# A change to a kernel

A Trainium2 kernel in raw Bass. Each change is traced through the code before it is run; then its result is given, and at the end why.

## The inputs

From the reference program:

~~~python
D_MODEL = 1024
BATCH = 1
SEQ = 512
DEPTH = 1
GRID_W = 64
CTX_LEN = 256
N_MOD = 6
RMS_EPS = 1e-6
NEG_INF = -1e30
NA_HEADS = 8
NA_HEAD_DIM = 64
NA_WIDTH = NA_HEADS * NA_HEAD_DIM
NA_WIN_R = 8
NA_WIN_C = 16
SC_WIDTH = 512
CONV_W = 3
GLA_HEADS = 4
GLA_KEY_WIDTH = D_MODEL // 2
GLA_VAL_WIDTH = D_MODEL
GLA_DK = GLA_KEY_WIDTH // GLA_HEADS
GLA_DV = GLA_VAL_WIDTH // GLA_HEADS
GLA_GATE_RANK = 16
GLA_GATE_TAU = 16.0
GLA_CHUNK = 64
N_BRANCH = 3
N_EXPERTS = 64
N_EXPERT_GROUPS = 8
TOPK_GROUPS = 4
TOP_K = 8
EXPERT_FF = 256
ROUTED_SCALE = 2.5
MOE_BLOCK = 256
KV_COLS = (NA_WIDTH, NA_WIDTH, GLA_KEY_WIDTH, GLA_VAL_WIDTH, 2 * GLA_GATE_RANK)
LAT_COLS = (NA_WIDTH, SC_WIDTH, SC_WIDTH, SC_WIDTH, GLA_KEY_WIDTH, GLA_VAL_WIDTH, N_BRANCH * D_MODEL)
IN_COLS = KV_COLS + LAT_COLS
N_KV = sum(KV_COLS)
N_IN = sum(IN_COLS)
COL_NAMES = ('k_na', 'v_na', 'k_gla', 'v_gla', 'gate_gla', 'q_na', 'b_sc', 'c_sc', 'x_sc', 'q_gla', 'r_gla', 'merge')
~~~

The reference program's inputs, by name, type and shape:

~~~text
x: float32 [1, 512, 1024]
c: float32 [1, 1024]
ctx: float32 [1, 256, 1024]
c_ctx: float32 [1024]
w_mod: float32 [1, 1024, 6144]
b_mod: float32 [1, 6144]
g_norm1: float32 [1, 1024]
g_norm2: float32 [1, 1024]
w_in: float32 [1, 1024, 9248]
na_rpb: float32 [1, 8, 15, 31]
w_branch_na: float32 [1, 512, 1024]
conv_w: float32 [1, 3, 512]
w_branch_sc: float32 [1, 512, 1024]
gla_gate_w: float32 [1, 2, 16, 512]
gla_gate_b: float32 [1, 2, 512]
gla_norm_g: float32 [1, 256]
w_branch_gla: float32 [1, 1024, 1024]
w_out: float32 [1, 1024, 1024]
w_router: float32 [1, 1024, 64]
b_router: float32 [1, 64]
w_exp_gate: float32 [1, 64, 1024, 256]
w_exp_up: float32 [1, 64, 1024, 256]
w_exp_down: float32 [1, 64, 256, 1024]
w_sh_gate: float32 [1, 1024, 256]
w_sh_up: float32 [1, 1024, 256]
w_sh_down: float32 [1, 256, 1024]
g_final: float32 [1024]
~~~

## The kernel

This version passes the check below. Parts that the changes do not touch are left out, as marked.

~~~python
from contextlib import ExitStack
import numpy as np
import concourse.bass as bass
from concourse import mybir
P = 128
D = 1024
KD = D // P
SEQ = 512
CTX = 256
TOK = SEQ + CTX
TT = SEQ // P
TC = CTX // P
# ... lines 13 to 16 left out
GL_H, GL_DK, GL_DV = 4, 128, 256
RANK = 16
TAU = 16.0
NE, NG, TOPG, TOPK, FF = 64, 8, 4, 8, 256
ROUTED_SCALE = 2.5
EPS = 1e-6
NEG = -1e30
ROUND = 2.0 ** 23
PEEL = 3
PAD = 65536.0
NBLK = (SEQ * TOPK + NE * (P - 1)) // P
NBLK += NBLK % 2
RPB_T = RPB_R * RPB_C
F = mybir.dt.float32
R = mybir.dt.float32r
I32 = mybir.dt.int32
U32 = mybir.dt.uint32
# ... lines 34 to 41 left out
class Chain:
    def __init__(self, sem):
        self.sem, self.n = sem, 0
    def __call__(self, eng, ins):
        self.n += 1
        ins.then_inc(self.sem, 1)
        eng.wait_ge(self.sem, self.n)
def plan_tiles():
    halves, chunks, tiles = [], {}, []
    counts = {"A": 0, "D": 0}
    def chunk(name, weight, col, outs, rows=2):
        first = len(halves)
# ... lines 54 to 56 left out
        for n, (kind, t) in enumerate(outs):
# ... lines 58 to 82 left out
    for j in range(2):
        for br, (weight, rows) in enumerate((("w_branch_na", 1), ("w_branch_sc", 1), ("w_branch_gla", 2))):
# ... lines 85 to 90 left out
    for i, name in enumerate(("sh2", "sc2", "gt2")):
        for j in range(2):
            chunk(("row", name, j), "w_mod", (3 + i) * D + 512 * j, row)
    chunk(("sh",), "w_sh", 0, tok)
    chunk(("down",), "w_sh_down", 0, [("down", t) for t in range(2 * TT)], 1)
# ... lines 96 to 102 stand in the diff
               "w_branch_gla": w_branch_gla[0], "w_out": w_out[0]}
    def at(name, shape, kb, dt=F):
        return nc.alloc_sbuf_tensor_at(name, shape, dt, offset=BASE + int(kb * KB))
    def sem(name):
        return es.enter_context(nc.semaphore(name))
# ... lines 108 to 112 left out
    def dram(name, shape, dt=F):
        return nc.dram_tensor(name, shape, dt, kind="Internal").ap()
    with es:
        PS = es.enter_context(nc.psum_tensor("PS", [P, 8, 512], F))
        fence = es.enter_context(nc.sbuf_tensor("fence", [P, 4], F))
        ident = at("ident", [P, P], 0)
        tri = at("tri", [P, 3, P], 0.5)
        namask = at("namask", [P, GRID], 2, I32)
# ... lines 121 to 142 left out
        landed = [sem(f"weights_landed{i}") for i in range(NRAW)]
        hi_done, lo_done, used = sem("hi_done"), sem("lo_done"), sem("half_used")
        tile_done = sem("tile_done")
        emptied = {"A": sem("emptied_by_act"), "D": sem("emptied_by_dve")}
        dch, ach = Chain(sem("dve_chain")), Chain(sem("act_chain"))
        pch = Chain(sem("pool_chain"))
# ... lines 149 to 153 left out
        for ch in CH.values():
# ... lines 155 to 157 left out
            freed[ch["last"]] = (tile_done, ch["tiles"][-1]["n"] + 1)
        splits_a, splits_d = [0], [0]
        nloads = [0]
        def load_to(eng, upto):
            while nloads[0] <= min(upto, len(HALVES) - 1):
# ... lines 163 to 172 left out
                elif w == "w_sh_down":
                    eng.dma_start(dst.rearrange("p (k h) n -> p k (h n)", h=2),
                                  w_sh_down[0].rearrange("(k p) n -> p k n", p=P)).then_inc(landed[i % NRAW], 16)
# ... lines 176 to 186 left out
        def split_lo(dve, upto):
            while splits_d[0] <= min(upto, len(HALVES) - 1):
                i = splits_d[0]
                splits_d[0] += 1
                dve.wait_ge(hi_done, i + 1)
                dve.tensor_tensor(wlo[:, i % NSPLIT], raw[:, i % NRAW], whi[:, i % NSPLIT].bitcast(F), ALU.subtract)\
                   .then_inc(lo_done, 1)
        def mm3(pe, o, ahi, alo, bhi, blo, start, stop):
# ... lines 195 to 203 stand in the diff
                    if first and tile["n"] >= 8:
                        before = TILES[tile["n"] - 8]
                        pe.wait_ge(emptied[before["who"]], before["nth"])
                    kind, t = tile["kind"], tile["t"]
                    bank = PS[:, tile["bank"], :]
                    ahi, alo = acts(kind)
                    if kind == "down":
                        for k in range(2):
                            lhs = slice((t // 2) * P, (t // 2 + 1) * P)
                            w = 2 * k + t % 2
                            mm = mm3(pe, bank, ahi[:, k, lhs], alo[:, k, lhs], whi[:, s, w], wlo[:, s, w], k == 0, k == 1)
                        mm.then_inc(tile_done, 1)
                        continue
                    for k in range(4):
                        kk = k + 4 * (i - ch["first"])
                        st, sp = first and k == 0, last and k == 3
                        if kind in ("tok", "tokc", "y"):
                            lhs = slice(t * P, (t + 1) * P)
                            mm = mm3(pe, bank, ahi[:, kk, lhs], alo[:, kk, lhs], whi[:, s, k], wlo[:, s, k], st, sp)
                        elif kind == "row":
                            mm = mm3(pe, bank, ahi[:, kk], alo[:, kk], whi[:, s, k], wlo[:, s, k], st, sp)
                        else:
                            o = bank[:, 0:CTX] if kind == "featc" else bank
                            cols = slice(t * P, (t + 1) * P)
                            mm = mm3(pe, o, whi[:, s, k, cols], wlo[:, s, k, cols], ahi[:, kk], alo[:, kk], st, sp)
                    if last:
                        mm.then_inc(tile_done, 1)
                if not last:
                    mm.then_inc(used, 1)
# ... lines 233 to 247 left out
                o = dst(tile["kind"], tile["t"])
# ... lines 249 to 261 left out
        cpy = sem("rpb_padded")
# ... lines 263 to 266 left out
        zero_done = sem("zeros")
        rpb_rep = dram("rpb_rep", [NA_H, GRID, RPB_T])
        LAST1 = CH[("mod", 3)]["last"]
        with nc.Block() as block:
            @block.sync
            def _(sp):
                sp.dma_start(ccol[:, 0, :], c[0].rearrange("(k p) -> p k", p=P), allow_slow_non_contiguous=True).then_inc(c_in, 16)
                sp.dma_start(ccol[:, 1, :], c_ctx.rearrange("(k p) -> p k", p=P), allow_slow_non_contiguous=True).then_inc(c_in, 16)
                load_to(sp, 2)
                sp.dma_start(brow[:, :], bass.AP(tensor=b_mod.tensor, offset=0, ap=[[0, P], [1, 2 * D]])).then_inc(b_in, 16)
                sp.dma_start(g1c[:, :], g_norm1[0].rearrange("(k p) -> p k", p=P), allow_slow_non_contiguous=True).then_inc(b_in, 16)
                load_to(sp, LAST1 + 3)
            @block.gpsimd
            def _(pool):
                pool.dma_start(ident[:, :], k_ident).then_inc(consts, 16)
                pool.dma_start(tri[:, :, :], k_tri.rearrange("m p t -> p m t")).then_inc(consts, 16)
                pool.dma_start(namask[:, :], k_mask).then_inc(consts, 16)
# ... lines 284 to 309 left out
            def _(dve):
# ... lines 311 to 315 left out
                dve.tensor_scalar(ssum[:, 0:TT + TC], ssum[:, 0:TT + TC], 1.0 / D, EPS, ALU.mult, ALU.add).then_inc(ms_done, 1)
# ... lines 317 to 320 left out
                for j in range(4):
# ... lines 322 to 324 left out
                    cols = slice(512 * j, 512 * j + 512)
                    dve.tensor_tensor(mrow[:, cols], PS[:, tile["bank"], :], brow[:, cols], ALU.add).then_inc(emptied["D"], 1)
# ... lines 327 to 329 left out
                dve.tensor_scalar(scale1[:, :, :], modc[:, KD:, :], 1.0, None, ALU.add).then_inc(modc_done, 1)
# ... lines 331 to 333 left out
                for k in range(KD):
# ... lines 335 to 344 left out
                    dve.tensor_tensor(hT_lo[:, k, :], hf[:, k % 2, 0:SEQ], hT_hi[:, k, :].bitcast(F), ALU.subtract).then_inc(hlo_done, 1)
                    dve.tensor_tensor(hc_lo[:, k, :], hf[:, k % 2, SEQ:], hc_hi[:, k, :].bitcast(F), ALU.subtract).then_inc(hlo_done, 1)
# ... lines 347 to 367 left out
        def acts(kind):
# ... lines 369 to 380 left out
        turned, turn_hi, turn_lo = sem("turned"), sem("turn_hi"), sem("turn_lo")
# ... lines 382 to 408 left out
        with nc.Block() as block:
# ... lines 410 to 482 left out
            def _(pe):
# ... lines 484 to 487 left out
                def score(i):
# ... lines 489 to 520 left out
        if dump == "na":
            return finish(nc, out, es, sem, onaT_hi, onaT_lo)
# ... lines 523 to 540 left out
        with nc.Block() as block:
# ... lines 542 to 557 left out
            def _(dve):
# ... lines 559 to 569 left out
                dve.tensor_tensor(wg_lo[:, :, :], wgp[:, :, :], wg_hi[:, :, :].bitcast(F), ALU.subtract).then_inc(wg_done, 1)
# ... lines 571 to 596 left out
        (logit_done, absd, expd, lnd, gdone, cumd, dsub, kexp, kfd, qfd, smidd, kT_done, kT_out, atd, atm, od, oout, ud, sdone) = (
            esem("gl_" + n) for n in "logit abs exp ln gate cum diff decays kf qf smid kT kT_out attn attn_out o o_out update state".split())
# ... lines 599 to 602 left out
        for j in range(TC + TT):
            for d in range(2):
                kind, t = order[d][j]
                lat = kind == "l"
                units.append(dict(d=d, j=j, lat=lat, t=t, tok=(0 if lat else SEQ) + t * P, vt=t if lat else TT + t,
                                  add=lat and t in seen, last=j == TC + TT - 1, nlat=sum(u["lat"] for u in units),
# ... lines 609 to 612 left out
        with nc.Block() as block:
# ... lines 614 to 640 left out
            def _(dve):
                dve.memset(one, 1.0).then_inc(absd, 1)
                for u, un in enumerate(units):
# ... lines 644 to 647 left out
                    dve.scalar_tensor_tensor(out=lgate[:, :], in0=PS[:, 0, :], scalar=0.0, in1=tneg[:, :],
                                             op0=ALU.min, op1=ALU.subtract).then_inc(gdone, 1)
# ... lines 650 to 659 left out
                    dve.tensor_tensor(eq[:, :, :], cum, edges[:, d, :, 0:1].to_broadcast([P, GL_H, P]), ALU.subtract).then_inc(dsub, 1)
                    dve.wait_ge(kexp, 3 * u + 3)
                    dve.tensor_tensor(ek[:, :, :], kgl[:, :, un["tok"]:un["tok"] + P], ek[:, :, :], ALU.mult).then_inc(kfd, 1)
                    if un["lat"]:
# ... lines 664 to 669 left out
                        dve.tensor_tensor(attn[:, :, :], PS[:, 2, :].rearrange("p (h t) -> p h t", h=GL_H),
                                          tri[:, d:d + 1, :].to_broadcast([P, GL_H, P]), ALU.mult).then_inc(atm, 1)
                    if un["lat"]:
                        dve.wait_ge(od, un["nlat"] + 1)
                        o = PS[:, 4:6, :].rearrange("p b n -> p (b n)")
                        if un["add"]:
                            dve.tensor_tensor(ogl[:, t, :], ogl[:, t, :], o, ALU.add).then_inc(oout, 1)
# ... lines 677 to 743 left out
        if dump == "gla":
            return finish(nc, out, es, sem, ogl)
# ... lines 746 to 755 left out
        gn_in, cw_in, osq, oms, opow, onrm, srd, srm, u0, ud2, cvd, bsd, bhi = (
            esem(n) for n in "gn_in cw_in o_squares o_ms o_rstd o_normed silu_r gated u_edges u_done conv b_times sc_hi".split())
        LAST5 = CH[("b",)]["last"]
        with nc.Block() as block:
            @block.sync
            def _(sp):
                sp.dma_start(gnr[:, :], bass.AP(tensor=gla_norm_g.tensor, offset=0, ap=[[0, P], [1, GL_DV]])).then_inc(gn_in, 16)
# ... lines 763 to 794 left out
            def _(dve):
                dve.wait_ge(osq, 1)
                dve.tensor_scalar(ssum[:, 0:16], ssum[:, 0:16], 1.0 / GL_DV, EPS, ALU.mult, ALU.add).then_inc(oms, 1)
# ... lines 798 to 834 left out
                for tile in CH[("b",)]["tiles"]:
# ... lines 836 to 839 left out
                    dve.tensor_tensor(oscT_lo[:, m, :], bsc[:, m % 2, :], oscT_hi[:, m, :].bitcast(F), ALU.subtract).then_inc(emptied["D"], 1)
# ... lines 841 to 854 left out
        ymul, yhi = sem("y_times"), sem("y_hi")
# ... lines 856 to 858 left out
        with nc.Block() as block:
# ... lines 860 to 867 left out
            def _(act):
                for n, (j, br) in enumerate(jb):
                    split_hi(act, CH[("gate", j, br)]["last"] + 2)
                    for tile in CH[("gate", j, br)]["tiles"]:
# ... lines 872 to 874 left out
                        act.activation(sgate[:, tile["t"], :], PS[:, tile["bank"], :], ACT.Sigmoid).then_inc(emptied["A"], 1)
# ... lines 876 to 881 left out
            def _(dve):
                for n, (j, br) in enumerate(jb):
                    split_lo(dve, CH[("gate", j, br)]["last"] + 2)
                    split_lo(dve, CH[("br", j, br)]["last"] + 2)
                    for tile in CH[("br", j, br)]["tiles"]:
# ... lines 887 to 891 left out
                        else:
                            dch(dve, dve.tensor_tensor(sgate[:, m, :], PS[:, tile["bank"], :], sgate[:, m, :], ALU.mult))
                            dve.tensor_tensor(yacc[:, m, :], yacc[:, m, :], sgate[:, m, :], ALU.add).then_inc(emptied["D"], 1)
                    dve.wait_ge(emptied["D"], CH[("br", j, br)]["tiles"][-1]["nth"])
                    if br == 2:
                        for m in range(4):
                            dve.wait_ge(yhi, 4 * j + m + 1)
                            ins = dve.tensor_tensor(yT_lo[:, 4 * j + m, :], yacc[:, m, :], yT_hi[:, 4 * j + m, :].bitcast(F), ALU.subtract)
                        dch(dve, ins)
            @block.tensor
            def _(pe):
                for j, br in jb:
                    project(pe, ("gate", j, br), acts)
                    project(pe, ("br", j, br), lambda kind: branch[kind])
        early.close()
        if dump == "y":
            return finish(nc, out, es, sem, yT_hi)
# ... lines 909 to 912 left out
        sh2 = at("sh2", [P, D], 108)
        sc2 = at("sc2", [P, D], 112)
        bm4 = at("bm4", [P, 4, D], 116)
        g2r = at("g2r", [P, D], 132)
# ... lines 917 to 925 stand in the diff
        h2_out, rt_done = sem("h2_out"), sem("router")
        h2_dram = dram("h2_dram", [SEQ, D])
        LASTM = CH[("out", 1)]["last"]
        with nc.Block() as block:
            @block.sync
            def _(sp):
                sp.dma_start(x1[:, :, :], x[0].rearrange("(t p) d -> p t d", p=P)).then_inc(rows_in, 16)
                sp.dma_start(bm4[:, :, :], bass.AP(tensor=b_mod.tensor, offset=2 * D, ap=[[0, P], [D, 4], [1, D]])).then_inc(rows_in, 16)
                load_to(sp, CH[("row", "gt2", 1)]["last"] + 3)
            @block.gpsimd
            def _(pool):
                pool.dma_start(g2r[:, :], bass.AP(tensor=g_norm2.tensor, offset=0, ap=[[0, P], [1, D]])).then_inc(cpy, 16)
# ... lines 938 to 952 left out
            def _(dve):
# ... lines 954 to 956 left out
                def rows(n, idx, dst):
                    for j in range(2):
# ... lines 959 to 961 left out
                        dve.tensor_tensor(dst[:, 512 * j:512 * j + 512], PS[:, tile["bank"], :], bm4[:, idx, 512 * j:512 * j + 512],
                                          ALU.add).then_inc(emptied["D"], 1)
                    dve.wait_ge(emptied["D"], tile["nth"])
                rows("gt1", 0, gt1)
                for j in range(2):
                    split_lo(dve, CH[("out", j)]["last"] + 2)
                    for tile in CH[("out", j)]["tiles"]:
# ... lines 969 to 974 left out
                        dve.tensor_tensor(o, o, ptmp[:, t % 2, :], ALU.add).then_inc(x1d, 1)
                dve.wait_ge(sqd2, 1)
                dve.tensor_scalar(ssum[:, 0:TT], ssum[:, 0:TT], 1.0 / D, EPS, ALU.mult, ALU.add).then_inc(ms2, 1)
# ... lines 978 to 981 left out
                dch(dve, dve.scalar_tensor_tensor(out=sc2[:, :], in0=sc2[:, :], scalar=1.0, in1=g2r[:, :], op0=ALU.add, op1=ALU.mult))
                dve.wait_ge(pw2, 1)
                for t in range(TT):
                    dch(dve, dve.scalar_tensor_tensor(out=h2[:, t, :], in0=x1[:, t, :], scalar=rstd[:, t:t + 1], in1=sc2[:, :],
                                                      op0=ALU.mult, op1=ALU.mult))
                    dve.tensor_tensor(h2[:, t, :], h2[:, t, :], sh2[:, :], ALU.add).then_inc(h2d, 1)
            @block.tensor
            def _(pe):
                pe.wait_ge(cs2, 1)
                cs = lambda kind: (csel_hi, csel_lo)
                for j in range(2):
                    project(pe, ("row", "gt1", j), cs)
                for j in range(2):
                    project(pe, ("out", j), lambda kind: (yT_hi, yT_lo))
                for n in ("sh2", "sc2", "gt2"):
                    for j in range(2):
                        project(pe, ("row", n, j), cs)
# ... lines 999 to 1012 stand in the diff
        sT_hi = at("sT_hi", [P, 2, SEQ], 112, R)
# ... lines 1014 to 1032 stand in the diff
        turn_banks = [b for b in range(4)]
# ... lines 1034 to 1072 stand in the diff
                    act.activation(sgl[:, tile["t"], :], PS[:, tile["bank"], 0:FF], ACT.Silu).then_inc(sgd, 1)
                turn_out_hi(act, sT_hi, 2, [B_T2, B_RT])
            @block.vector
            def _(dve):
                dve.wait_ge(wrd, 1)
# ... lines 1078 to 1085 stand in the diff
                dch(dve, ins)
                dch(dve, dve.tensor_tensor(gs[:, :, :], g8[:, :, :, 0], g8[:, :, :, 1], ALU.add))
                for t in range(TT):
                    ins = dve.max(gtop[:, t, :], gs[:, t, :])
                dch(dve, ins)
                dch(dve, dve.tensor_tensor(gmask[:, :, :], gs[:, :, :], gtop[:, :, TOPG - 1:TOPG].to_broadcast([P, TT, NG]), ALU.is_ge))
                gm = gmask[:, :, :, None].to_broadcast([P, TT, NG, NE // NG])
                r4 = lambda a: a[:, :, :].rearrange("p t (g e) -> p t g e", g=NG)
                dch(dve, dve.tensor_tensor(r4(selm), r4(sel), gm, ALU.mult))
                dch(dve, dve.tensor_scalar(gmask[:, :, :], gmask[:, :, :], 1.0, -NEG, ALU.subtract, ALU.mult))
                dch(dve, dve.tensor_tensor(r4(selm), r4(selm), gm, ALU.add))
                for t in range(TT):
                    ins = dve.max(top8[:, t, :], selm[:, t, :])
                dch(dve, ins)
                for t in range(TT):
                    ins = dve.match_replace(rep[:, t, :], top8[:, t, :], selm[:, t, :], -3e38)
# ... lines 1102 to 1108 stand in the diff
                                                  in1=wsum[:, :, None].to_broadcast([P, TT, NE]), op0=ALU.mult, op1=ALU.mult))
                dve.wait_ge(rank_done, 1)
                dch(dve, dve.tensor_copy(cnt[:, :], PS[:, B_CT, 0:NE]))
                dch(dve, dve.tensor_scalar(nbl[:, :], cnt[:, :], 0.0, None, ALU.is_gt))
                for m in range(1, TT):
                    dch(dve, dve.scalar_tensor_tensor(out=nbl[:, :], in0=cnt[:, :], scalar=float(m * P), in1=nbl[:, :],
                                                      op0=ALU.is_gt, op1=ALU.add))
                dch(dve, dve.tensor_tensor_scan(bend[:, :], ones[:, 0:NE], nbl[:, :], 0.0, ALU.mult, ALU.add))
                dch(dve, dve.tensor_tensor(bst[:, :], bend[:, :], nbl[:, :], ALU.subtract))
                dve.scalar_tensor_tensor(out=vpos[:, :, :], in0=bst[:, None, :].to_broadcast([P, TT, NE]), scalar=float(P),
                                         in1=PS[:, B_RK, 0:TT * NE].rearrange("p (t e) -> p t e", t=TT),
                                         op0=ALU.mult, op1=ALU.add).then_inc(rank_read, 1)
                dve.wait_ge(rank_read, 1)
                dch(dve, dve.scalar_tensor_tensor(out=vpos[:, :, :], in0=vpos[:, :, :], scalar=1.0, in1=chosen[:, :, :],
                                                  op0=ALU.add, op1=ALU.mult))
# ... lines 1124 to 1135 stand in the diff
                    dch(dve, dve.tensor_tensor(eqk[:, :, :], eqk[:, :, :], gw[:, t:t + 1, :].to_broadcast([P, TOPK, NE]), ALU.mult))
                    dch(dve, dve.tensor_reduce(wk[:, t, :], eqk[:, :, :], AX.X, ALU.add))
                for tile in sh_tiles:
                    dve.wait_ge(sgd, tile["t"] + 1)
                    dve.tensor_tensor(shid[:, tile["t"], :], PS[:, tile["bank"], FF:], sgl[:, tile["t"], :], ALU.mult).then_inc(emptied["D"], 1)
                split_lo(dve, len(HALVES))
                turn_out_lo(dve, sT_lo, sT_hi, 2, [B_T2, B_RT])
                for tile in CH[("down",)]["tiles"]:
                    dve.wait_ge(tile_done, tile["n"] + 1)
                    t, h = divmod(tile["t"], 2)
                    dve.tensor_copy(shacc[:, t, 512 * h:512 * h + 512], PS[:, tile["bank"], :]).then_inc(emptied["D"], 1)
            @block.tensor
            def _(pe):
# ... lines 1149 to 1161 stand in the diff
                    for j in range(t + 1):
                        pe.matmul(PS[:, B_RK, t * NE:(t + 1) * NE], tri[:, 2, :] if j == t else ones[:, :], chosen[:, j, :],
                                  start=(j == 0), stop=(j == t))
# ... lines 1165 to 1170 stand in the diff
                project(pe, ("down",), lambda kind: (sT_hi, sT_lo))
        mhi = at("mhi", [P, 6, 2048], 104, R)
        mlo = at("mlo", [P, 6, 2048], 152, R)
        wraw = at("wraw", [P, 6, 2048], 152)
        xg = at("xg", [P, 2, D], 12)
        xT_hi = at("xT_hi", [P, 2, KD, P], 20, R)
        xT_lo = at("xT_lo", [P, 2, KD, P], 28, R)
        mhid = at("mhid", [P, 2, FF], 36)
        hT2_hi = at("hT2_hi", [P, 2, 2, P], 38, R)
# ... lines 1180 to 1196 stand in the diff
        MAXP = NBLK // 2
        MINP = SEQ * TOPK // P // 2
        def steps(eng, body, last):
            n_pairs = eng.value_load(blkint[0:1, 1:2], min_val=MINP - PEEL, max_val=MAXP - PEEL) + PEEL
# ... lines 1201 to 1209 left out
        def block_of(i, u, back, k):
            b = i * 2 + (u - back)
            return b, (u - back) % 2, not (isinstance(b, int) and b < 0) and (k is None or back > k)
        def some(n):
            return not isinstance(n, int) or n > 0
        def landings(i, u, back):
            return i + ((u - back) // 2 + 1)
        def sent(i, u, back):
            return i * 16 + ((u - back) // 2) * 16
# ... lines 1219 to 1225 stand in the diff
                        return
                    e = sp.value_load(blkrow[0:1, DS(b, 1)], min_val=0, max_val=NE - 1)
                    s = 3 * par + pc
                    if some(b - 1):
                        sp.wait_ge((gu0_done, gu_done, dn_done)[pc], b - 1)
                    if pc < 2:
                        dst = wraw[:, s].rearrange("p (c g f) -> p c g f", c=4, g=2)
                        for g, w in enumerate((w_exp_gate, w_exp_up)):
                            src = w[0][DS(e, 1)].rearrange("a (p c) f -> p (a c) f", p=P)[:, 4 * pc:4 * pc + 4, :]
                            sp.dma_start(dst[:, :, g, :], src).then_inc(wland[s], 16)
                    else:
                        src = w_exp_down[0][DS(e, 1)].rearrange("a (p c) n -> p (a c n)", p=P)
# ... lines 1238 to 1240 left out
                    load(i, u, 0, k, 1)
                    load(i, u, 1, k, 2)
                steps(sp, body, 1)
            @block.gpsimd
# ... lines 1245 to 1251 stand in the diff
                        return
                    if some(b - 1):
                        pool.wait_ge(xg_in[par], i * 16)
                        pool.wait_ge(xT_t, b - 1)
                    pool.tensor_copy(idxcur[:, par:par + 1], tokidx[:, DS(b, 1)]).then_inc(idx_done, 1)
                    pool.wait_ge(idx_done, b + 1)
                    pool.sem_inc(idx_seen, 1)
                    pool.indirect_dma_start(xg[:, par, :], None, h2_dram, bass.IndirectOffsetOnAxis(ap=idxcur[:, par:par + 1], axis=0),
                                            bounds_check=SEQ - 1, oob_is_err=False).then_inc(xg_in[par], 16)
                def scatter(i, u, k):
# ... lines 1262 to 1266 left out
                    pool.tensor_copy(slotcur[:, par:par + 1], slotidx[:, DS(b, 1)]).then_inc(slot_done, 1)
                    pool.wait_ge(slot_done, b + 1)
                    pool.sem_inc(idx_seen, 1)
                    pool.wait_ge(y_a, b + 1)
                    pool.wait_ge(y_d, b + 1)
                    pool.sem_inc(idx_seen, 1)
                    pool.indirect_dma_start(y_dram, bass.IndirectOffsetOnAxis(ap=slotcur[:, par:par + 1], axis=0), ysb[:, par, :], None,
                                            bounds_check=SEQ * TOPK - 1, oob_is_err=False).then_inc(y_out[par], 16)
# ... lines 1275 to 1281 left out
            def _(act):
# ... lines 1283 to 1296 left out
                def rows_hi(i, u, k):
                    b, par, there = block_of(i, u, 0, k)
                    if there:
                        act.wait_ge(xT_t, b + 1)
                        if some(b - 1):
                            act.wait_ge(gu_done, b - 1)
                        for h in range(2):
                            act.activation(xT_hi[:, par, 4 * h:4 * h + 4, :], PS[:, 2 + h, :], ACT.Copy).then_inc(xT_hid, 1)
# ... lines 1305 to 1322 left out
                    result(i, u, k)
                    hi(i, u, 0, k, 1)
                    silu(i, u, k)
                    hi(i, u, 1, k, 2)
# ... lines 1327 to 1336 stand in the diff
                        return
                    s = 3 * par + pc
                    dve.wait_ge(mhi_done[pc], b + 1)
                    dve.tensor_tensor(mlo[:, s, :], wraw[:, s, :], mhi[:, s, :].bitcast(F), ALU.subtract).then_inc(mlo_done[pc], 1)
# ... lines 1341 to 1347 left out
                def rows_lo(i, u, k):
                    b, par, there = block_of(i, u, 0, k)
                    if there:
                        for h in range(2):
                            dve.wait_ge(xT_hid, b * 2 + (h + 1))
                            dve.tensor_tensor(xT_lo[:, par, 4 * h:4 * h + 4, :], PS[:, 2 + h, :],
                                              xT_hi[:, par, 4 * h:4 * h + 4, :].bitcast(F), ALU.subtract).then_inc(xT_lod, 1)
                def hidden_lo(i, u, k):
                    b, par, there = block_of(i, u, 2, k)
                    if there:
                        dve.wait_ge(hT_hid, b + 1)
                        dve.tensor_tensor(hT2_lo[:, par], PS[:, 4, 0:2 * P], hT2_hi[:, par].bitcast(F), ALU.subtract).then_inc(hT_lod, 1)
# ... lines 1360 to 1370 left out
                    result(i, u, k)
                    lo(i, u, 0, k, 1)
                    hidden(i, u, k)
                    lo(i, u, 1, k, 2)
# ... lines 1375 to 1382 stand in the diff
                        pe.wait_ge(xg_in[par], i * 16 + 16)
                        if some(b):
                            pe.wait_ge(xT_lod, b * 2)
                        for c in range(KD):
                            mm = pe.transpose(PS[:, 2 + c // 4, (c % 4) * P:(c % 4 + 1) * P], xg[:, par, c:D:KD], ident[:, :])
                        mm.then_inc(xT_t, 1)
                def turn_hidden(i, u, k):
                    b, par, there = block_of(i, u, 2, k)
                    if there:
# ... lines 1392 to 1394 left out
                        for c in range(2):
                            mm = pe.transpose(PS[:, 4, c * P:(c + 1) * P], mhid[:, par, c:FF:2], ident[:, :])
                        mm.then_inc(hT_t, 1)
                def gate_up(i, u, k):
                    b, par, there = block_of(i, u, 1, k)
                    if there:
                        pe.wait_ge(xT_lod, b * 2 + 2)
                        for pc in range(2):
# ... lines 1403 to 1408 left out
                            mm.then_inc(gu_done if pc else gu0_done, 1)
# ... lines 1410 to 1431 left out
        HK = TOPK // 2
# ... lines 1433 to 1436 left out
        y_in = [sem(f"rows_in{i}") for i in range(NYB)]
        summed, gf_in, x2d, sq3, ms3, pw3, find, out_done = (sem(n) for n in "summed gf_in x2 squares3 ms3 rstd3 final out_done".split())
        with nc.Block() as block:
            @block.sync
            def _(sp):
                rows = y_dram.rearrange("(t p k) d -> t p k d", t=TT, p=P)
                for n in range(2 * TT):
# ... lines 1444 to 1447 left out
                    if n == 0:
                        sp.dma_start(gfr[:, :], bass.AP(tensor=g_final.tensor, offset=0, ap=[[0, P], [1, D]])).then_inc(gf_in, 16)
# ... lines 1450 to 1465 left out
            def _(dve):
                for n in range(TT * TOPK):
                    t, k = divmod(n, TOPK)
                    part = n // HK
                    dve.wait_ge(y_in[part % NYB], 16 * (part // NYB + 1))
                    if n:
                        dve.wait_ge(summed, n)
                    dve.scalar_tensor_tensor(out=shacc[:, t, :], in0=yb[:, part % NYB, k % HK, :], scalar=wk[:, t, k:k + 1], in1=shacc[:, t, :],
                                             op0=ALU.mult, op1=ALU.add).then_inc(summed, 1)
                    if k == TOPK - 1:
                        dve.wait_ge(summed, n + 1)
                        dch(dve, dve.tensor_tensor(shacc[:, t, :], shacc[:, t, :], gt2[:, :], ALU.mult))
                        dve.tensor_tensor(fin[:, t, :], x1[:, t, :], shacc[:, t, :], ALU.add).then_inc(x2d, 1)
                        dve.wait_ge(sq3, t + 1)
                        dve.tensor_scalar(ssum[:, t:t + 1], ssum[:, t:t + 1], 1.0 / D, EPS, ALU.mult, ALU.add).then_inc(ms3, 1)
# ... lines 1481 to 1486 left out
def finish(nc, out, es, sem, *ts):
    s = sem("dump")
    with nc.Block() as block:
        @block.sync
        def _(sp):
            n = 0
            for t in ts:
                f = int(np.prod(t.shape[1:]))
                fl = t[:] if len(t.shape) == 2 else t[:].rearrange("p a b -> p (a b)")
                sp.dma_start(bass.AP(tensor=out.tensor, offset=n, ap=[[f, P], [1, f]]), fl.bitcast(F)).then_inc(s, 16)
# ... lines 1497 to 1499 left out
_INS = ['x', 'c', 'ctx', 'c_ctx', 'w_mod', 'b_mod', 'g_norm1', 'g_norm2', 'w_in', 'na_rpb', 'w_branch_na', 'conv_w',
        'w_branch_sc', 'gla_gate_w', 'gla_gate_b', 'gla_norm_g', 'w_branch_gla', 'w_out', 'w_router', 'b_router',
        'w_exp_gate', 'w_exp_up', 'w_exp_down', 'w_sh_gate', 'w_sh_up', 'w_sh_down', 'g_final']
def shape_constants():
    s, t = np.arange(P)[:, None], np.arange(P)[None, :]
    tri = np.stack([s <= t, s >= t, s < t]).astype(np.float32)
    q, k = (np.arange(P) % GRID)[:, None], np.arange(GRID)[None, :]
# ... lines 1507 to 1515 stand in the diff
    nc = _bacc.Bacc("TRN2", target_bir_lowering=False, num_devices=1)
    arrays, args = {}, []
    tables = shape_constants()
    for name in _INS + list(tables):
        a = np.ascontiguousarray(inputs[name] if name in inputs else tables[name])
        arrays[f"in_{name}_dram"] = a
        args.append(nc.dram_tensor(f"in_{name}_dram", a.shape, mybir.dt.from_np(a.dtype), kind="ExternalInput").ap())
    out = nc.dram_tensor("out_0_dram", (SEQ, D), F, kind="ExternalOutput").ap()
    build(nc, *args, out)
    r = _run(nc, [arrays], core_ids=[0])
    return r.results[0]["out_0_dram"].reshape(1, SEQ, D)
~~~

## The check

Each version is built for the chip and then run in the instruction-level simulator with its race detector on. The run must end, and the outputs must be finite and agree with the reference within bounds. A version can fail by a data race, a semaphore race, a deadlock, NaN or inf, wrong values, a read of memory that it has not written, or a refusal by the build. The simulator fills memory that was never written with NaN and refuses most reads of bytes that still belong to an earlier tile.

## Change 1, to the kernel above

~~~diff
--- before.py
+++ after.py
@@ -96,7 +96,7 @@
     return halves, chunks, tiles
 def build(nc, x, c, ctx, c_ctx, w_mod, b_mod, g_norm1, g_norm2, w_in, na_rpb, w_branch_na, conv_w, w_branch_sc,
           gla_gate_w, gla_gate_b, gla_norm_g, w_branch_gla, w_out, w_router, b_router, w_exp_gate, w_exp_up,
-          w_exp_down, w_sh_gate, w_sh_up, w_sh_down, g_final, k_ident, k_tri, k_mask, k_iota, k_slot, out, dump=None):
+          w_exp_down, w_sh_gate, w_sh_up, w_sh_down, g_final, k_ident, k_tri, k_mask, k_iota, k_slot, k_cols, out, dump=None):
     HALVES, CH, TILES = plan_tiles()
     es = ExitStack()
     weights = {"w_mod": w_mod[0], "w_in": w_in[0], "w_branch_na": w_branch_na[0], "w_branch_sc": w_branch_sc[0],
@@ -195,9 +195,9 @@
             pe.matmul(o, ahi, bhi, start=start, stop=False)
             pe.matmul(o, alo, bhi, start=False, stop=False)
             return pe.matmul(o, ahi, blo, start=False, stop=stop)
-        def project(pe, name, acts):
+        def project(pe, name, acts, part=None):
             ch = CH[name]
-            for i in range(ch["first"], ch["last"] + 1):
+            for i in range(ch["first"], ch["last"] + 1) if part is None else [ch["first"] + part]:
                 pe.wait_ge(lo_done, i + 1)
                 s, first, last = i % NSPLIT, i == ch["first"], i == ch["last"]
                 for tile in ch["tiles"]:
@@ -917,9 +917,9 @@
         ptmp = at("ptmp", [P, 2, 512], 136)
         brt = at("brt", [P, NE], 140)
         h2 = at("h2", [P, TT, D], 148)
-        wr = at("wr", [P, KD, NE], 196)
-        wr_hi = at("wr_hi", [P, KD, NE], 198, R)
-        wr_lo = at("wr_lo", [P, KD, NE], 200, R)
+        wr = at("wr", [P, KD, P], 196)
+        wr_hi = at("wr_hi", [P, KD, P], 134, R)
+        wr_lo = at("wr_lo", [P, KD, P], 142, R)
         h2T_hi = at("h2T_hi", [P, KD, SEQ], 164, R)
         h2T_lo = at("h2T_lo", [P, KD, SEQ], 180, R)
         rows_in, cs2, x1d, h2d, g1rows, sqd2, ms2, pw2, wrd = (sem(n) for n in "rows_in csel2 x1 h2 rows squares2 ms2 rstd2 wr".split())
@@ -999,14 +999,17 @@
         if dump == "h2":
             return finish(nc, out, es, sem, h2)
         wk = at("wk", [P, TT, TOPK], 202)
-        dest = at("dest", [P, TT, TOPK], 202.25, U32)
         tokidx = at("tokidx", [P, NBLK], 202.5, U32)
         blkrow = at("blkrow", [1, P], 203, I32)
         blkcol = at("blkcol", [P, 4], 203.5)
         blkint = at("blkint", [P, 4], 203.625, I32)
         iota = at("iota", [P, TT], 203.75)
-        slot = at("slot", [P, TT * TOPK], 203.875)
-        pad = at("pad", [P, P], 204)
+        slot = at("slot", [P, TT, TOPK], 203.875)
+        cols = at("cols", [P, P], 204)
+        slotidx = at("slotidx", [P, NBLK], 205, U32)
+        rowhot = at("rowhot", [P, 2, TOPK, P], 148)
+        blkhot = at("blkhot", [P, 2, TOPK, NBLK], 156)
+        scoreT = at("scoreT", [NE, SEQ], 146)
         ones = at("ones", [P, P], 204.5)
         shid = at("shid", [P, TT, FF], 104)
         sgl = at("sgl", [P, TT, FF], 108)
@@ -1014,19 +1017,19 @@
         sT_lo = at("sT_lo", [P, 2, SEQ], 116, R)
         def pk(name, shape, kb):
             return at(name, [P] + shape, kb)
-        score, sel, selm, rep = (pk(n, [TT, NE], 120 + i) for i, n in enumerate(("score", "sel", "selm", "rep")))
+        sel, selm, rep = (pk(n, [TT, NE], 121 + i) for i, n in enumerate(("sel", "selm", "rep")))
         chosen, gw, vpos = (pk(n, [TT, NE], 124 + i) for i, n in enumerate(("chosen", "gw", "vpos")))
         g8 = pk("g8", [TT, NG, 8], 127)
         gs, gtop, gmask, top8, d1 = (pk(n, [TT, 8], 128 + 0.125 * i) for i, n in enumerate(("gs", "gtop", "gmask", "top8", "d1")))
         wsum = pk("wsum", [TT], 128.75)
         cnt, nbl, bend, bst, jle = (pk(n, [NE], 129 + 0.25 * i) for i, n in enumerate(("cnt", "nbl", "bend", "bst", "jle")))
         eqk = pk("eqk", [TOPK, NE], 131)
-        (wr_in, h2T_done, scored, sgd, hidd, chosen_done, rank_done, rank_read, dest_done, blk_done, zeros2, sc_out,
-         tok0, tokd, blk_out, blk_in, ones_done, shd) = (sem(n) for n in (
-             "wr_in h2T scored sh_silu sh_hid chosen ranks ranks_read dest blocks zeros2 lists_out lists_zero "
-             "lists_in blk_out blk_in ones sh_down").split())
-        tok_dram = dram("tok_dram", [NBLK * P, 1])
-        blk_dram = dram("blk_dram", [P, 1], I32)
+        dest, dblk, drow = (pk(n, [TT, TOPK], 130.25 + 0.125 * i) for i, n in enumerate(("dest", "dblk", "drow")))
+        lists, nolist = (pk(n, [NBLK], 133 + 0.375 * i) for i, n in enumerate(("lists", "nolist")))
+        (wr_in, h2T_done, scored, scoreT_t, sgd, hidd, chosen_done, rank_done, rank_read, blk_done, blk_t, zeros2,
+         hot_done, hot_used, ones_done) = (sem(n) for n in (
+             "wr_in h2T scored scores_turned sh_silu sh_hid chosen ranks ranks_read blocks blocks_turned zeros2 "
+             "onehots onehots_used ones_done".split()))
         sh_tiles = CH[("sh",)]["tiles"]
         nb = [(sh_tiles[0]["bank"] + i) % 8 for i in range(8)]
         B_RT, B_RK, B_CT, B_T2 = nb[4], nb[5], nb[6], nb[7]
@@ -1034,39 +1037,27 @@
         with nc.Block() as block:
             @block.sync
             def _(sp):
-                sp.dma_start(wr[:, :, :], w_router[0].rearrange("(k p) n -> p k n", p=P)).then_inc(wr_in, 16)
+                sp.dma_start(wr[:, :, 0:NE], w_router[0].rearrange("(k p) n -> p k n", p=P)).then_inc(wr_in, 16)
                 sp.dma_start(brt[:, :], bass.AP(tensor=b_router.tensor, offset=0, ap=[[0, P], [1, NE]])).then_inc(wr_in, 16)
                 sp.dma_start(iota[:, :], k_iota).then_inc(wr_in, 16)
-                sp.dma_start(slot[:, :], k_slot).then_inc(wr_in, 16)
+                sp.dma_start(slot[:, :, :], k_slot).then_inc(wr_in, 16)
+                sp.dma_start(cols[:, :], k_cols).then_inc(wr_in, 16)
                 sp.dma_start(h2_dram.rearrange("(t p) d -> p t d", p=P), h2[:, :, :]).then_inc(h2_out, 16)
                 load_to(sp, len(HALVES))
-                sp.wait_ge(blk_done, 1)
-                sp.dma_start(blk_dram[:, :], blkint[:, 0:1], allow_slow_non_contiguous=True).then_inc(blk_out, 16)
-                sp.wait_ge(blk_out, 16)
-                sp.dma_start(blkrow[:, :], blk_dram.rearrange("p a -> a p")).then_inc(blk_in, 16)
                 sp.wait_ge(h2_out, 16)
-                sp.wait_ge(blk_in, 16)
+                sp.wait_ge(wr_in, 80)
             @block.gpsimd
             def _(pool):
-                pool.memset(pad[:, :], PAD).then_inc(zeros2, 1)
+                pool.memset(wr[:, :, NE:], 0.0).then_inc(zeros2, 1)
                 pool.memset(ones[:, :], 1.0).then_inc(ones_done, 1)
-                pool.wait_ge(zeros2, 1)
-                pool.dma_start(tok_dram.rearrange("(b p) a -> b (p a)", p=P), pad[0:NBLK, :]).then_inc(tok0, 16)
-                pool.wait_ge(tok0, 16)
-                pool.wait_ge(wr_in, 64)
-                pool.wait_ge(dest_done, 1)
-                for t in range(TT):
-                    for k in range(TOPK):
-                        pool.indirect_dma_start(tok_dram, bass.IndirectOffsetOnAxis(ap=dest[:, t, k:k + 1], axis=0),
-                                                slot[:, t * TOPK + k:t * TOPK + k + 1], None).then_inc(sc_out, 16)
-                pool.wait_ge(sc_out, 16 * TT * TOPK)
             @block.scalar
             def _(act):
-                act.wait_ge(wr_in, 64)
+                act.wait_ge(wr_in, 80)
+                act.wait_ge(zeros2, 1)
                 act.activation(wr_hi[:, :, :], wr[:, :, :], ACT.Copy).then_inc(wrd, 1)
                 turn_out_hi(act, h2T_hi, KD, turn_banks)
                 act.wait_ge(h2T_done, 1)
-                act.activation(score[:, :, :], PS[:, B_RT, 0:TT * NE], ACT.Sigmoid).then_inc(scored, 1)
+                act.activation(scoreT[:, :], PS[0:NE, B_RT, :], ACT.Sigmoid).then_inc(scored, 1)
                 split_hi(act, CH[("sh",)]["last"] + 2)
                 for tile in sh_tiles:
                     act.wait_ge(tile_done, tile["n"] + 1)
@@ -1078,8 +1069,9 @@
                 dve.tensor_tensor(wr_lo[:, :, :], wr[:, :, :], wr_hi[:, :, :].bitcast(F), ALU.subtract).then_inc(wrd, 1)
                 turn_out_lo(dve, h2T_lo, h2T_hi, KD, turn_banks)
                 split_lo(dve, CH[("sh",)]["last"] + 2)
-                dve.wait_ge(scored, 1)
-                dch(dve, dve.tensor_tensor(sel[:, :, :], score[:, :, :], brt[:, None, :].to_broadcast([P, TT, NE]), ALU.add))
+                dve.wait_ge(scoreT_t, 1)
+                score = PS[:, B_RT, 0:TT * NE].rearrange("p (t e) -> p t e", t=TT)
+                dch(dve, dve.tensor_tensor(sel[:, :, :], score, brt[:, None, :].to_broadcast([P, TT, NE]), ALU.add))
                 for t in range(TT):
                     for g in range(NG):
                         ins = dve.max(g8[:, t, g, :], sel[:, t, g * 8:(g + 1) * 8])
@@ -1102,7 +1094,7 @@
                 dch(dve, ins)
                 dve.tensor_tensor(chosen[:, :, :], rep[:, :, :], selm[:, :, :], ALU.not_equal).then_inc(chosen_done, 1)
                 dve.wait_ge(chosen_done, 1)
-                dch(dve, dve.tensor_tensor(gw[:, :, :], score[:, :, :], chosen[:, :, :], ALU.mult))
+                dch(dve, dve.tensor_tensor(gw[:, :, :], score, chosen[:, :, :], ALU.mult))
                 dch(dve, dve.tensor_reduce(wsum[:, :], gw[:, :, :], AX.X, ALU.add))
                 dch(dve, dve.reciprocal(wsum[:, :], wsum[:, :]))
                 dch(dve, dve.scalar_tensor_tensor(out=gw[:, :, :], in0=gw[:, :, :], scalar=ROUTED_SCALE,
@@ -1124,12 +1116,35 @@
                 for t in range(TT):
                     ins = dve.max(d1[:, t, :], vpos[:, t, :])
                 dch(dve, ins)
-                dve.tensor_scalar(dest[:, :, :], d1[:, :, :], 1.0, None, ALU.subtract).then_inc(dest_done, 1)
+                dch(dve, dve.tensor_scalar(dest[:, :, :], d1[:, :, :], 1.0, None, ALU.subtract))
+                dch(dve, dve.tensor_scalar(dblk[:, :, :], dest[:, :, :], 1.0 / P, 0.5 * (P - 1) / P, ALU.mult, ALU.subtract))
+                dch(dve, dve.tensor_scalar(dblk[:, :, :], dblk[:, :, :], ROUND, ROUND, ALU.add, ALU.subtract))
+                dch(dve, dve.scalar_tensor_tensor(out=drow[:, :, :], in0=dblk[:, :, :], scalar=-float(P), in1=dest[:, :, :],
+                                                  op0=ALU.mult, op1=ALU.add))
                 dch(dve, dve.tensor_scalar(jle[:, :], bend[:, :], iota[:, 0:1], None, ALU.is_le))
                 dch(dve, dve.tensor_reduce(blkcol[:, 0:1], jle[:, :], AX.X, ALU.add))
+                dve.tensor_scalar(blkcol[:, 0:1], blkcol[:, 0:1], float(NE - 1), None, ALU.min).then_inc(blk_done, 1)
                 dch(dve, dve.tensor_scalar(blkcol[:, 1:2], bend[:, NE - 1:NE], 0.5, 0.25 - PEEL, ALU.mult, ALU.add))
                 dch(dve, dve.tensor_scalar(blkint[:, 1:2], blkcol[:, 1:2], ROUND, ROUND, ALU.add, ALU.subtract))
-                dve.tensor_scalar(blkint[:, 0:1], blkcol[:, 0:1], float(NE - 1), None, ALU.min).then_inc(blk_done, 1)
+                dve.wait_ge(h2_out, 16)
+                for t in range(TT):
+                    if t >= 2:
+                        dve.wait_ge(hot_used, t - 1)
+                    dve.tensor_tensor(rowhot[:, t % 2], cols[:, None, :].to_broadcast([P, TOPK, P]),
+                                      drow[:, t, :, None].to_broadcast([P, TOPK, P]), ALU.is_equal)
+                    dch(dve, dve.tensor_tensor(blkhot[:, t % 2], cols[:, None, 0:NBLK].to_broadcast([P, TOPK, NBLK]),
+                                               dblk[:, t, :, None].to_broadcast([P, TOPK, NBLK]), ALU.is_equal))
+                    dve.tensor_tensor(blkhot[:, t % 2], blkhot[:, t % 2], slot[:, t, :, None].to_broadcast([P, TOPK, NBLK]), ALU.mult)\
+                       .then_inc(hot_done, 1)
+                dve.wait_ge(blk_t, 1)
+                dch(dve, dve.tensor_copy(blkrow[0:1, :], PS[0:1, B_CT, 0:P]))
+                dve.wait_ge(hot_used, TT)
+                dch(dve, dve.tensor_scalar(nolist[:, :], PS[:, B_T2, 0:NBLK], 0.0, PAD, ALU.is_equal, ALU.mult))
+                dch(dve, dve.scalar_tensor_tensor(out=lists[:, :], in0=PS[:, B_T2, 0:NBLK], scalar=1.0, in1=nolist[:, :],
+                                                  op0=ALU.subtract, op1=ALU.add))
+                dch(dve, dve.tensor_copy(slotidx[:, :], lists[:, :]))
+                dch(dve, dve.tensor_scalar(lists[:, :], lists[:, :], 1.0 / TOPK, 0.5 * (TOPK - 1) / TOPK, ALU.mult, ALU.subtract))
+                dch(dve, dve.tensor_scalar(tokidx[:, :], lists[:, :], ROUND, ROUND, ALU.add, ALU.subtract))
                 for t in range(TT):
                     vb = vpos[:, t:t + 1, :].to_broadcast([P, TOPK, NE])
                     dch(dve, dve.tensor_tensor(eqk[:, :, :], vb, d1[:, t, :, None].to_broadcast([P, TOPK, NE]), ALU.is_equal))
@@ -1149,13 +1164,14 @@
                 turn(pe, lambda t, m: h2[:, t, m * P:(m + 1) * P], KD, turn_banks)
                 pe.wait_ge(turn_lo, nturn[0])
                 pe.wait_ge(wrd, 2)
-                for t in range(TT):
-                    for k in range(KD):
-                        lhs = slice(t * P, (t + 1) * P)
-                        mm = mm3(pe, PS[:, B_RT, t * NE:(t + 1) * NE], h2T_hi[:, k, lhs], h2T_lo[:, k, lhs], wr_hi[:, k], wr_lo[:, k],
-                                 k == 0, k == KD - 1)
+                for k in range(KD):
+                    mm = mm3(pe, PS[:, B_RT, :], wr_hi[:, k], wr_lo[:, k], h2T_hi[:, k], h2T_lo[:, k], k == 0, k == KD - 1)
                 mm.then_inc(h2T_done, 1)
-                project(pe, ("sh",), lambda kind: (h2T_hi, h2T_lo))
+                pe.wait_ge(scored, 1)
+                for t in range(TT):
+                    mm = pe.transpose(PS[:, B_RT, t * NE:(t + 1) * NE], scoreT[:, t * P:(t + 1) * P], ident[0:NE, 0:NE])
+                mm.then_inc(scoreT_t, 1)
+                project(pe, ("sh",), lambda kind: (h2T_hi, h2T_lo), part=0)
                 pe.wait_ge(chosen_done, 1)
                 pe.wait_ge(ones_done, 1)
                 for t in range(TT):
@@ -1165,6 +1181,15 @@
                 for j in range(TT):
                     mm = pe.matmul(PS[:, B_CT, 0:NE], ones[:, :], chosen[:, j, :], start=(j == 0), stop=(j == TT - 1))
                 mm.then_inc(rank_done, 1)
+                project(pe, ("sh",), lambda kind: (h2T_hi, h2T_lo), part=1)
+                pe.wait_ge(blk_done, 1)
+                pe.matmul(PS[0:1, B_CT, 0:P], blkcol[:, 0:1], ident[:, :], start=True, stop=True).then_inc(blk_t, 1)
+                for t in range(TT):
+                    pe.wait_ge(hot_done, t + 1)
+                    for k in range(TOPK):
+                        mm = pe.matmul(PS[:, B_T2, 0:NBLK], rowhot[:, t % 2, k], blkhot[:, t % 2, k],
+                                       start=(t == 0 and k == 0), stop=(t == TT - 1 and k == TOPK - 1))
+                    mm.then_inc(hot_used, 1)
                 pe.wait_ge(emptied["D"], sh_tiles[-1]["nth"])
                 turn(pe, lambda t, m: shid[:, t, m * P:(m + 1) * P], 2, [B_T2, B_RT])
                 pe.wait_ge(turn_lo, nturn[0])
@@ -1180,17 +1205,14 @@
         hT2_lo = at("hT2_lo", [P, 2, 2, P], 40, R)
         ysb = at("ysb", [P, 2, D], 42)
         msg = at("msg", [P, 2, FF], 50)
-        tokT = at("tokT", [NBLK, P], 52)
-        tokf = at("tokf", [P, NBLK], 52.5)
-        slotidx = at("slotidx", [P, NBLK], 53, U32)
         idxcur = at("idxcur", [P, 2], 53.5, U32)
         slotcur = at("slotcur", [P, 2], 53.625, U32)
         y_dram = dram("y_dram", [SEQ * TOPK, D])
         wland = [sem(f"expert_landed{i}") for i in range(6)]
         mhi_done, mlo_done = ([sem(f"ex_{n}{pc}") for pc in range(3)] for n in ("hi", "lo"))
-        (tokT_in, tokT_t, tokidx_done, gu0_done, idx_done, idx_seen, xT_t, xT_hid, xT_lod,
+        (gu0_done, idx_done, idx_seen, xT_t, xT_hid, xT_lod,
          gu_done, silud, mhidd, hT_t, hT_hid, hT_lod, dn_done, y_a, y_d, slot_done, xg_zero) = (sem(n) for n in (
-             "lists_back lists_turned tokidx ex_half_used idx_col idx_seen ex_xT ex_xT_hi ex_xT_lo "
+             "ex_half_used idx_col idx_seen ex_xT ex_xT_hi ex_xT_lo "
              "ex_gate_up ex_silu ex_hid ex_hidT ex_hidT_hi ex_hidT_lo ex_down y_act y_dve slot_col ex_x_zero".split()))
         xg_in, y_out = ([sem(f"{n}{u}") for u in range(2)] for n in ("expert_x_in", "y_out"))
         DS = bass.ds
@@ -1219,7 +1241,6 @@
         with nc.Block() as block:
             @block.sync
             def _(sp):
-                sp.dma_start(tokT[:, :], tok_dram.rearrange("(b p) a -> b (p a)", p=P)).then_inc(tokT_in, 16)
                 def load(i, u, back, k, pc):
                     b, par, there = block_of(i, u, back, k)
                     if not there:
@@ -1245,7 +1266,6 @@
             def _(pool):
                 pool.memset(xg[:, :, :], 0.0).then_inc(xg_zero, 1)
                 pool.wait_ge(xg_zero, 1)
-                pool.wait_ge(tokidx_done, 1)
                 def gather(i, u, k):
                     b, par, there = block_of(i, u, 0, k)
                     if not there:
@@ -1327,10 +1347,6 @@
                 steps(act, body, 3)
             @block.vector
             def _(dve):
-                dve.wait_ge(tokT_t, 1)
-                dch(dve, dve.tensor_copy(slotidx[:, :], PS[:, 7, 0:NBLK]))
-                dch(dve, dve.tensor_scalar(tokf[:, :], PS[:, 7, 0:NBLK], 1.0 / TOPK, 0.5 * (TOPK - 1) / TOPK, ALU.mult, ALU.subtract))
-                dve.tensor_scalar(tokidx[:, :], tokf[:, :], ROUND, ROUND, ALU.add, ALU.subtract).then_inc(tokidx_done, 1)
                 def lo(i, u, back, k, pc):
                     b, par, there = block_of(i, u, back, k)
                     if not there:
@@ -1375,8 +1391,6 @@
                 steps(dve, body, 3)
             @block.tensor
             def _(pe):
-                pe.wait_ge(tokT_in, 16)
-                pe.transpose(PS[:, 7, 0:NBLK], tokT[:, :], ident[0:NBLK, 0:NBLK]).then_inc(tokT_t, 1)
                 def turn_rows(i, u, k):
                     b, par, there = block_of(i, u, 0, k)
                     if there:
@@ -1507,9 +1521,9 @@
     start = np.clip(q - WIN_C // 2, 0, GRID - WIN_C)
     mask = ((k >= start) & (k < start + WIN_C)).astype(np.int32)
     iota = np.arange(SEQ, dtype=np.float32).reshape(TT, P).T.copy()
-    slot = iota[:, :, None] * TOPK + np.arange(TOPK, dtype=np.float32)
+    slot = iota[:, :, None] * TOPK + np.arange(1, TOPK + 1, dtype=np.float32)
     return {"k_ident": np.eye(P, dtype=np.float32), "k_tri": tri, "k_mask": mask, "k_iota": iota,
-            "k_slot": slot.reshape(P, TT * TOPK).astype(np.float32)}
+            "k_slot": slot.astype(np.float32), "k_cols": np.tile(np.arange(P, dtype=np.float32), (P, 1))}
 def kernel(**inputs):
     import concourse.bacc as _bacc
     from concourse.bass_utils import run_bass_kernel_spmd as _run
~~~

### Trace

1. Hunks in order.
- `build` gains `k_cols`; `project` gains `part`.
- `wr`, `wr_hi`, `wr_lo` become [P,8,128] at KiB 196, 134, 142.
- `dest` moves and becomes fp32. New: `cols` (204), `rowhot` (148), `blkhot` (156), `scoreT` (146); `slotidx` moves to 205.
- `score` leaves SBUF. New: `dblk`, `drow`, `lists`, `nolist`, and semaphores `scoreT_t`, `blk_t`, `hot_done`, `hot_used`. `tok_dram` and `blk_dram` go.
- SP: five loads on `wr_in`, wait 80.
- Pool: memset of `wr[:, :, NE:]`; scatter removed.
- ACT: waits `zeros2`; Sigmoid into `scoreT`.
- DVE: `score` is read from bank B_RT; one-hot loop; `blkrow`, `slotidx`, `tokidx` written here.
- PE: transposed router matmul, four transposes into B_RT, shared chunk in two parts, matmuls into B_CT and B_T2.
- Expert block: the `tokT` path and the `tokidx_done` wait go.
- Host: `slot` is offset by 1; `k_cols` added.

2. SBUF ranges per partition, in KiB. `wr` 196–200. `wr_hi` 134–138. `wr_lo` 142–146. `scoreT` 512×4 B gives 146–148. `eqk` 131–133. `dest`, `dblk`, `drow` are 128 B each, 130.25–130.625, after `jle` (130–130.25). NBLK = (4096+64·127)//128 = 95, made even: 96. `lists` 133–133.375, `nolist` to 133.75. `brt` 140–140.25 lies between `wr_hi` and `wr_lo`. `rowhot` 148–156 and `blkhot` 156–162 lie on `h2` (148–164). `slotidx` ends at 205.375; BASE is left out, and the growth over `ones` is 384 B. `wr_hi` covers `g2r` and `ptmp`, last used in the previous block. The only live overlap is the one with `h2`.

3. Are `h2`'s readers finished before `rowhot` is written? The store is closed by `dve.wait_ge(h2_out, 16)`. PE's `turn` precedes the transposes that raise `scoreT_t`, which DVE waits for. Each new name is written whole before its first read: `wr` by the DMA (columns 0:64) plus the memset (64:128), and ACT waits for both `wr_in` 80 and `zeros2`. DVE's read of `wr` follows `wrd` 1. Five DMAs × 16 = 80 matches.

4. Bank B_RT. Router matmuls write [128,512] fp32, one bank, then `h2T_done`. ACT reads partitions 0:64 and raises `scored`. PE waits `scored` 1, transposes [64,128] into [128,64] columns, fp32 out, and raises `scoreT_t`. DVE reads `score` twice, each with a single PSUM input. The next PE write is the turn after `emptied["D"]`, which DVE raises from `shid`, behind the `dch` on `gw`. That chain is closed.

5. Does the split of `project` disturb banks? Parts 0 and 1 write the four shared banks nb[0..3]; the rank matmuls between them go to nb[5] and nb[6], so their `start` clears other banks only. DVE runs `split_lo(... last + 2)` before waiting for `scoreT_t`. Halves beyond `last` could need a slot freed by part 1, which now follows `chosen_done`; `split_hi`, `NSPLIT` and `freed` are partly left out, so this cycle cannot be tested from the printed lines. Previously `chosen_done` was awaited after both halves, so the dependence is new and stays open.

6. Bank B_CT. DVE reads it in `dch(tensor_copy(cnt...))`; PE writes `PS[0:1, B_CT, 0:P]` after `blk_done`, raised later on DVE. DVE reads it after `blk_t`. The matmul has K=128, M=1, N=128 in fp32. No gap there.

7. Neighbours around `blk_done`. `tensor_reduce(blkcol[:, 0:1])` is chained, then `min` in place raises `blk_done`; the next two instructions touch `blkcol[:, 1:2]`, different bytes from PE's read of column 0. `blkint[:, 1:2]` is chained.

8. One-hot loop by hand.
- t=0: write `rowhot[0]` with no increment, write `blkhot[0]` with `dch`, multiply in place, `hot_done`=1. PE waits 1, runs 8 matmuls, `hot_used`=1.
- t=1: slot 1, `hot_done`=2, `hot_used`=2.
- t=2: DVE waits `hot_used`≥1, so slot 0's readers are complete. It rewrites slot 0; `hot_done`=3.
- t=3: waits `hot_used`≥2; `hot_done`=4; `hot_used`=4 meets `wait_ge(hot_used, TT)`.

Is the `rowhot` write covered without its own increment? The Trainium skill page "PSUM — Partial Sum Buffer" says the VectorE queue is strict FIFO and engine-attached increments fire on completion; `hot_done` comes two DVE instructions later, with a `dch` wait between. The reader is PE, gated by that increment. `drow`, `dblk` are chained; `cols` and `slot` landed before `wrd` 1, since ACT waited for 80.

9. Bank B_T2. One group of 32 matmuls, `start` only on the first, N=96. DVE reads after `hot_used`=4, one PSUM input per instruction, chained. PE's later turn into B_T2 waits for `emptied["D"]` from `shid`, which follows these reads on DVE. Earlier tenants of banks nb[4..7] belong to the previous block or to the h2 turn. The h2 turn uses banks 0–3, drained by `turn_lo`.

10. Deadlock among new waits. PE part 1 needs `lo_done` only; `blk_done` comes after `rank_done`, which PE raises before part 1. ACT's Silu waits `tile_done` from part 1; DVE reaches `sgd` only after the lists. `h2_out` is issued before `load_to`. No printed cycle.

11. Rounding of `dblk`. The value is dest/128 − 0.49609375, then +2^23 −2^23. For dest in block b≥1 the value lies within b±0.496 and the sum is above 2^23, spacing 1, so it rounds to b: dest=128 gives 0.504 → 1; dest=255 gives 1.496 → 1. For block 0 and small dest the value is negative: dest=0 gives −0.496. The sum then falls below 2^23, where fp32 spacing is 0.5, and rounds to 2^23−0.5, so `dblk` = −0.5. This holds while dest/128 − 0.496 < −0.25, that is dest ≤ 31. For dest=32 the value is −0.246 and rounds to 0.

12. Consequence. `dblk` is fp32, so −0.5 is kept. `drow` = 64 + dest. `is_equal` against `cols` 0..95 never matches −0.5, so `blkhot` is zero for those pairs. PSUM rows 0..31 of column 0 hold 0, `nolist` = 65536, `lists` = 65535. Those rows are treated as padding: the scatter with `bounds_check=SEQ * TOPK - 1, oob_is_err=False` skips them. The first non-empty expert always has `bst`=0 and ranks from 0, so dest=0 exists on every input.

13. The passing code uses the same trick for `tokidx`: slot 0 gives −0.4375 → −0.5, but it is written to U32, which converts it to an integer; only `dblk` keeps the fraction.

14. What is read. Up to 32 rows of `y_dram` are never written. The final block loads all rows through `rows = y_dram.rearrange(...)` into `yb`; no printed line clears `y_dram`, and the old `pad` served only `tok_dram`. Unwritten memory holds NaN, so `yb * wk + shacc` becomes NaN for those tokens and reaches the output. The semaphore `zero_done` exists earlier, but `y_dram` is declared only here, after it.

15. Weighing. The printed synchronisation closes; the split-slot cycle of step 5 is possible but untestable. The rounding fault is certain on every schedule: rows of the first block are dropped and their `y_dram` rows stay NaN. It is expected to show as NaN in `yb` and the output, rather than a refused read or finite errors.

Verdict before the run: it produces NaN or inf (chance of passing: 6 in 100).

### Result

The version produced NaN or inf.

~~~text
NonfiniteError: y_dram has 4096 nan elements, 0.78125%
~~~

## Trying a fix

Steps 11, 12 and 14 found it. The 4096 NaN elements of `y_dram` are likely four unwritten rows of D = 1024, in a load of 524288 elements. `dblk` must round to whole 0: adding 1.5 * ROUND keeps spacing 1. `tokidx` repeats the slip, hidden by U32.

~~~diff
--- before.py
+++ after.py
@@ -1119,5 +1119,5 @@
                 dch(dve, dve.tensor_scalar(dest[:, :, :], d1[:, :, :], 1.0, None, ALU.subtract))
                 dch(dve, dve.tensor_scalar(dblk[:, :, :], dest[:, :, :], 1.0 / P, 0.5 * (P - 1) / P, ALU.mult, ALU.subtract))
-                dch(dve, dve.tensor_scalar(dblk[:, :, :], dblk[:, :, :], ROUND, ROUND, ALU.add, ALU.subtract))
+                dch(dve, dve.tensor_scalar(dblk[:, :, :], dblk[:, :, :], 1.5 * ROUND, 1.5 * ROUND, ALU.add, ALU.subtract))
                 dch(dve, dve.scalar_tensor_tensor(out=drow[:, :, :], in0=dblk[:, :, :], scalar=-float(P), in1=dest[:, :, :],
                                                   op0=ALU.mult, op1=ALU.add))
@@ -1145,5 +1145,5 @@
                 dch(dve, dve.tensor_copy(slotidx[:, :], lists[:, :]))
                 dch(dve, dve.tensor_scalar(lists[:, :], lists[:, :], 1.0 / TOPK, 0.5 * (TOPK - 1) / TOPK, ALU.mult, ALU.subtract))
-                dch(dve, dve.tensor_scalar(tokidx[:, :], lists[:, :], ROUND, ROUND, ALU.add, ALU.subtract))
+                dch(dve, dve.tensor_scalar(tokidx[:, :], lists[:, :], 1.5 * ROUND, 1.5 * ROUND, ALU.add, ALU.subtract))
                 for t in range(TT):
                     vb = vpos[:, t:t + 1, :].to_broadcast([P, TOPK, NE])
~~~

Around 12582912 the fp32 spacing is 1 on both sides, so -0.496 rounds to 0 and `dest` 0 to 31 get `dblk` 0 and `drow` equal to `dest`. Larger values round as before, and no sum nears 2^24. No instruction, wait or byte is added. The failing run reached the final read of `y_dram`, so a deadlock earlier is unlikely; a wrong value hidden by the NaN remains the main risk. Chance of passing: 92 in 100.

The patched version passed the check.

The run confirms that `dblk` was the fault and that rounding it about 1.5 * ROUND cures it; the patched version was not run on a chip. Nothing of the change is given up. The `tokidx` edit was not tested alone, and the passing kernel did without it. `blkint[:, 1:2]` needs no such edit: at least 32 blocks are in use, so its value is at least 13.25.

## Why change 1 failed

The rule: adding and subtracting 2^23 is sure to round to the nearest whole number only where the sum stays at or above 2^23 and below 2^24. It follows from the fp32 format. Before the change the lists were scattered to the integer indices held in `dest`, and no equality test took a rounded value.

A chip would be harmed too (not run): the Trainium skill page "VectorE: DVE Perf Modes" gives fp32 internal compute, so the same rows would be dropped and stale `y_dram` bytes summed into the output.

The trace in hindsight. Steps 11, 12 and 14 decided it, and they hold. The message names `y_dram` itself, ahead of `yb` or the output that steps 14 and 15 expected.

The split-slot cycle left open in step 5 is settled for the simulator: the patched version has the same lines and its run ended. Steps 2 (`BASE`) and 5 (`split_hi`, `NSPLIT`, `freed`) rested on left-out lines. Step 13 rested on an unprinted conversion rule for −0.5 into U32. Step 14 assumed that no left-out line clears `y_dram`, which the message bears out.

To carry over. When a change rounds with an add-and-subtract constant and keeps the result in fp32 for an equality test, evaluate the smallest input: with 2^23, a negative value falls where the spacing is 0.5 and need not round to an integer.
